# A change to a kernel

A Trainium2 kernel in Tile for eight cores. Each change is traced through the code before it is run; then its result is given, and at the end why.

## The inputs

From the reference program:

~~~python
D_MODEL = 1024
BATCH = 1
SEQ = 256
DEPTH = 1
GRID_W = 64
RET_HEADS = 4
RET_DK = 64
RET_DV = 64
NAT_HEADS = 4
NAT_DIM = 64
NAT_KH = 8
NAT_KW = 16
HGRN_HEADS = 4
HGRN_DK = 64
HGRN_DV = 64
DIFF_HEADS = 4
DIFF_DQK = 64
DIFF_DV = 128
N_BRANCH = 4
CHUNK = 64
Q_BLOCK = 128
N_EXPERTS = 64
TOP_K = 8
N_GROUPS = 8
TOPK_GROUPS = 4
EXPERT_HIDDEN = 256
SHARED_HIDDEN = 256
ROUTED_SCALE = 2.5
MOE_BLOCK = 128
EPS = 1e-5
MASK_VALUE = -1e30
ALPHA = (2.0 * DEPTH) ** 0.25
BETA = (8.0 * DEPTH) ** -0.25
RET_QK = RET_HEADS * RET_DK
RET_V = RET_HEADS * RET_DV
NAT_W = NAT_HEADS * NAT_DIM
HGRN_K = HGRN_HEADS * HGRN_DK
HGRN_V = HGRN_HEADS * HGRN_DV
DIFF_QK = DIFF_HEADS * 2 * DIFF_DQK
DIFF_V = DIFF_HEADS * DIFF_DV
SPLITS = (RET_QK, RET_QK, RET_V, RET_V,
          NAT_W, NAT_W, NAT_W,
          HGRN_K, HGRN_K, HGRN_K, HGRN_V, HGRN_V,
          DIFF_QK, DIFF_QK, DIFF_V)
IN_WIDTH = sum(SPLITS)
kernel_name = 'hybrid_gated_encoder_block'
def setup_float32(seed: int = 0) -> dict:
    key = jax.random.key(0)
    ks = iter(jax.random.split(key, 32))
    nrm = lambda shape, scale: scale * jax.random.normal(next(ks), shape, jnp.float32)
    L, D = DEPTH, D_MODEL
    return {
        'x': nrm((BATCH, SEQ, D), 1.0),
        'ln_in_g': 1.0 + nrm((D,), 0.02),
        'ln_in_b': nrm((D,), 0.02),
        'w_in': nrm((L, D, IN_WIDTH), D ** -0.5),
        'w_gate': nrm((L, D, N_BRANCH * D), D ** -0.5),
        'b_gate': nrm((L, N_BRANCH * D), 0.1),
        'w_br_ret': nrm((L, RET_V, D), RET_V ** -0.5),
        'w_br_nat': nrm((L, NAT_W, D), NAT_W ** -0.5),
        'w_br_hgrn': nrm((L, HGRN_V, D), HGRN_V ** -0.5),
        'w_br_diff': nrm((L, DIFF_V, D), DIFF_V ** -0.5),
        'w_out': nrm((L, D, D), BETA * D ** -0.5),
        'ret_gn': 1.0 + nrm((L, RET_HEADS, RET_DV), 0.02),
        'nat_rpb': nrm((L, NAT_HEADS, 2 * NAT_KH - 1, 2 * NAT_KW - 1), 0.1),
        'hgrn_lb': nrm((L, 2, HGRN_K), 1.0),
        'hgrn_gn': 1.0 + nrm((L, HGRN_HEADS, HGRN_DV), 0.02),
        'diff_lambda': nrm((L, 4, DIFF_DQK), 0.1),
        'diff_subln': 1.0 + nrm((L, DIFF_HEADS, DIFF_DV), 0.02),
        'ln1_g': 1.0 + nrm((L, D), 0.02),
        'ln1_b': nrm((L, D), 0.02),
        'w_router': nrm((L, D, N_EXPERTS), D ** -0.5),
        'router_bias': nrm((L, N_EXPERTS), 0.01),
        'w_e_gate': nrm((L, N_EXPERTS, D, EXPERT_HIDDEN), D ** -0.5),
        'w_e_up': nrm((L, N_EXPERTS, D, EXPERT_HIDDEN), D ** -0.5),
        'w_e_down': nrm((L, N_EXPERTS, EXPERT_HIDDEN, D), BETA * EXPERT_HIDDEN ** -0.5),
        'w_s_gate': nrm((L, D, SHARED_HIDDEN), D ** -0.5),
        'w_s_up': nrm((L, D, SHARED_HIDDEN), D ** -0.5),
        'w_s_down': nrm((L, SHARED_HIDDEN, D), BETA * SHARED_HIDDEN ** -0.5),
        'ln2_g': 1.0 + nrm((L, D), 0.02),
        'ln2_b': nrm((L, D), 0.02),
    }
def setup_float32(seed=0):
    import zlib
    import numpy as np
    out = dict(_drawn_inputs(seed))
    spreads = {}
    factors = {'ret_gn': 3.95,
     'nat_rpb': 3.574,
     'hgrn_gn': 4.619,
     'diff_subln': 3.894,
     'ln2_g': 3.112,
     'ln2_b': 2.739}
    for name, (base, spread) in spreads.items():
        noise = np.random.default_rng([zlib.crc32(name.encode()), seed]).standard_normal(out[name].shape)
        drawn = base * np.exp(spread * noise) if base else spread * noise
        out[name] = jnp.asarray(drawn.astype(out[name].dtype))
    for name, factor in factors.items():
        out[name] = (out[name] * factor).astype(out[name].dtype)
    return out
def setup_inputs():
    return {k: jnp.asarray(v).astype(jnp.bfloat16) for k, v in setup_float32(0).items()}
~~~

## The kernel

This version passes the check below. Parts that the changes do not touch are left out, as marked.

~~~python
import math
from contextlib import ExitStack
import concourse.bass as bass
from concourse import mybir
BF = mybir.dt.bfloat16
F32 = mybir.dt.float32
F16 = mybir.dt.float16
I32 = mybir.dt.int32
U16 = mybir.dt.uint16
AF = mybir.ActivationFunctionType
OP = mybir.AluOpType
AXX = mybir.AxisListType.X
G8 = [list(range(8))]
AX = ("core_a", "core_b", "hbm")
EPS = 1e-5
ALPHA = 2.0 ** 0.25
SL = 64
NB = 256 // SL - 1
NL = 6
SLOTS = [(0, 1024, 64), (256, 1280, 64), (2048, 3072, 128), (2304, 3136, 128), (768, 3584, 128),
         (2816, 3648, 128), (512, 1536, 64), (2560, 4096, 128), (1792, 4160, 128)]
def input_shard_spec():
    e = (None, AX, None, None)
    return {
        "w_e_gate": e, "w_e_up": e, "w_e_down": e,
        "w_br_ret": (None, None, AX), "w_br_nat": (None, None, AX),
        "w_br_hgrn": (None, None, AX), "w_br_diff": (None, None, AX),
        "w_out": (None, AX, None),
        "w_s_gate": (None, None, AX), "w_s_up": (None, None, AX), "w_s_down": (None, AX, None),
    }
def kernel(tc, ins, outs):
    with ExitStack() as st:
        _body(st, tc, ins, outs)
def _body(st, tc, ins, outs):
    nc = tc.nc
    V, A, PE, PL, SP = nc.vector, nc.scalar, nc.tensor, nc.gpsimd, nc.sync
    cp = st.enter_context(tc.sbuf_pool(name="cp", bufs=1))
    wk = st.enter_context(tc.sbuf_pool(name="wk", bufs=2))
    ps = st.enter_context(tc.psum_pool(name="ps", bufs=8))
    def T(shape, dt, name, tag=None):
        return cp.tile(shape, dt, name=name, tag=tag or name)
    def PS(name, dt=F32):
        return ps.tile([128, 512 if dt == F32 else 1024], dt, name=name, tag="ps")
    A.preload_act_table_set("natural_log_exp_and_others")
    pid = nc.partition_id()
    h = pid % 4
    isb = pid // 4
    jj = T([128, 64], I32, "jj")
    ii = T([128, 64], I32, "ii")
    PL.iota(jj[:], [[0, 64]], base=0, channel_multiplier=1)
    PL.iota(ii[:].rearrange("p (a b) -> p a b", a=2), [[0, 2], [1, 32]], base=0, channel_multiplier=0)
    cji = T([128, 64], I32, "cji")
    PL.iota(cji[:], [[1, 64]], base=0, channel_multiplier=0)
    id16 = T([128, 128], F16, "id16")
    idb = T([128, 128], BF, "idb")
    warm = T([128, 256], F16, "warm")
    for i, v in enumerate((id16, idb)):
        V.memset(v[:], 0.0)
        tc.keep_in_program_order(PL.affine_select(out=v[:], in_=v[:], pattern=[[1, 128]], compare_op=OP.not_equal, fill=1.0, base=0, channel_multiplier=-1))
    V.memset(warm[:], 0.0)
    x_sb = T([128, 2, 1024], BF, "x_sb", "pm")
    for t in range(2):
        SP.dma_start(out=x_sb[:, t, :], in_=ins["x"][0, t * 128:(t + 1) * 128, :])
    rows = T([64, 128], BF, "rows")
    V.memset(rows[32:64, :], 0.0)
    A.dma_start(out=rows[0:8, :], in_=ins["ln_in_g"][:].rearrange("(k p) -> k p", p=128))
    A.dma_start(out=rows[8:16, :], in_=ins["ln_in_b"][:].rearrange("(k p) -> k p", p=128))
    xo = T([128, 256], BF, "xo")
    for t in range(2):
        A.dma_start(out=xo[t * 64:(t + 1) * 64, :], in_=ins["x"][0, bass.ds(pid * 16 + t * 128, 16), :].rearrange("pp (q j) -> q pp j", q=4))
    wall = T([128, 8, 6144], BF, "wall")
    weg = lambda e: wall[:, e, 0:2048].rearrange("p (k n) -> p k n", k=8)
    weu = lambda e: wall[:, e, 2048:4096].rearrange("p (k n) -> p k n", k=8)
    wed = lambda e: wall[:, e, 4096:6144].rearrange("p (k n) -> p k n", k=2)
    chain = []
    def bulk(out, in_, depth=4):
        d = SP.dma_start(out=out, in_=in_)
        if len(chain) >= depth:
            tc.add_manual_dep(d.ins, chain[-depth].ins.name,
                              mybir.DependencyInfo(mybir.DependencyClass.Sync, mybir.DependencyReason.DATA),
                              reason="limit the transfers in flight")
        chain.append(d)
# ... lines 83 to 105 left out
    bulk(wo[:], ins["w_out"][0])
    wr = T([128, 8, 64], BF, "wr")
    bulk(wr[:], ins["w_router"][0].rearrange("(k p) n -> p k n", p=128))
    wsg = T([128, 8, 2, 32], BF, "wsg")
    bulk(wsg[:, :, 0, :], ins["w_s_gate"][0].rearrange("(k p) n -> p k n", p=128))
    bulk(wsg[:, :, 1, :], ins["w_s_up"][0].rearrange("(k p) n -> p k n", p=128))
    wsd = T([32, 1024], BF, "wsd")
    bulk(wsd[:], ins["w_s_down"][0])
    def load_expert(e):
        for hf in range(2):
            ks = slice(hf * 4, hf * 4 + 4)
            bulk(weg(e)[:, ks, :], ins["w_e_gate"][0, e].rearrange("(k p) n -> p k n", p=128)[:, ks, :])
            bulk(weu(e)[:, ks, :], ins["w_e_up"][0, e].rearrange("(k p) n -> p k n", p=128)[:, ks, :])
        for hf in range(2):
            bulk(wed(e)[:, hf, :], ins["w_e_down"][0, e].rearrange("(k p) n -> p k n", p=128)[:, hf, :])
# ... lines 121 to 142 left out
    hc = T([128, 3], F32, "hc")
    V.tensor_copy(hc[:].unsqueeze(1), hc4[:, bass.ds(h, 1), :])
    scr = wall[:, 5, :].bitcast(F32)
    dist = scr[:, 0:512].bitcast(I32)
# ... lines 147 to 179 left out
    V.memset(wps[0][:, 0:1], 0.0)
    def keep_warm(n, rhs=None):
        w = wps[0]
        rhs = warm[:] if rhs is None else rhs
        for i in range(n):
            tc.keep_in_program_order(PE.matmul(w[:, 0:256], lhsT=warm[:, 0:128], rhs=rhs, start=True, stop=True))
    thr = T([128, NL - 1], F32, "thr")
    for lv in range(1, NL):
# ... lines 188 to 202 left out
    for t in range(2):
# ... lines 204 to 207 left out
        A.activation(rstd[:, t:t + 1], lnv[:, t:t + 1], AF.Exp, scale=-0.5)
        V.tensor_scalar(xn[:, t, :], x_sb[:, t, :], mv[:, t, 0:1], rstd[:, t:t + 1], op0=OP.subtract, op1=OP.mult)
    cols = T([128, 64], F32, "cols")
    hT = T([128, 8, 256], F16, "hT", "hT")
    where = {0: (0, 0), 1: (0, 1), 2: (0, 2), 3: (0, 3), 4: (2, 0), 5: (1, 0), 6: (1, 1), 7: (1, 2)}
    KO = (0, 5, 1, 2, 6, 3, 7, 4)
    hcol = T([128, 6], F32, "hcol")
    def head_col(i):
        colp2 = PS("colp2", BF)
        PE.transpose(colp2[:, 0:64], rows[:], idb[0:64, 0:64])
        V.tensor_copy(cols[:, 16:64], colp2[:, 16:64])
        if i == 0:
            V.tensor_scalar(hcol[:, 0:1], cols[:, bass.ds(h + 48, 1)], 0.8, None, op0=OP.mult)
        else:
            V.tensor_copy(hcol[:, 1:2], cols[:, bass.ds(h + 52, 1)])
        for b in range(4):
            PL.tensor_scalar(hcol[:, 2 + b:3 + b], cols[:, bass.ds(pid + (16 + b * 8), 1)], -1.0, None, op0=OP.mult)
# ... lines 225 to 230 left out
    def gate_mm(b, ks):
        for k in ks:
            tc.keep_in_program_order(PE.matmul(gps[b // 2][:, (b % 2) * 256:(b % 2 + 1) * 256], lhsT=wgt[:, k, b, :], rhs=hT[:, k, :],
                                               start=(k == 0), stop=(k == 7)))
    def gates(half):
        hb = slice(half * 2, half * 2 + 2)
        lg = scr[:, 2048:3072].rearrange("p (b n) -> p b n", b=4)
        for b in (half * 2, half * 2 + 1):
            A.activation(lg[:, b, :], gps[half][:, (b % 2) * 256:(b % 2 + 1) * 256], AF.Exp, bias=hcol[:, 2 + b:3 + b], scale=-1.0)
        A.activation(lg[:, hb, :], lg[:, hb, :], AF.Ln, bias=1.0)
        return A.activation(gate[:, hb, :], lg[:, hb, :], AF.Exp, scale=-1.0)
    def rms_tail(oall, g_col, out, mult, v):
        osq = wk.tile([128, 256], BF, name="osq", bufs=1)
# ... lines 244 to 246 left out
        rs = wk.tile([128, 256], F32, name="rs", bufs=1)
        if mult is not None:
            tt = wk.tile([128, 256], F32, name="tt", tag="sg2", bufs=1)
            V.scalar_tensor_tensor(tt[:], oall, g_col, mult, op0=OP.mult, op1=OP.mult)
        A.activation(rs[:], msp[:, 0:256], AF.Ln, bias=epst[:])
        A.activation(rs[:], rs[:], AF.Exp, scale=-0.5)
        if mult is None:
            V.scalar_tensor_tensor(out, oall, g_col, rs[:], op0=OP.mult, op1=OP.mult)
        else:
            V.tensor_tensor(out, tt[:], rs[:], op=OP.mult)
    def proj(out, s, n, rhs_of_k):
        for k in KO:
            PE.matmul(out, lhsT=wq[:, k, s:s + n, :].rearrange("p s n -> p (s n)"), rhs=rhs_of_k(k), start=(k == KO[0]), stop=(k == KO[-1]))
    bsel = T([128, 128], F32, "bsel")
    def own_stats(z, after=None):
        s6 = wk.tile([128, 6], F32, name="s6")
        bn = V.bn_stats(s6[:], z)
        if after is not None:
            tc.add_manual_dep(bn.ins, after.ins.name, mybir.DependencyInfo(mybir.DependencyClass.Sync, mybir.DependencyReason.DATA),
                              reason="not ahead of the arms")
        m2 = wk.tile([128, 2], F32, name="m2")
        V.bn_aggr(m2[:], s6[:])
        V.scalar_tensor_tensor(m2[:, 1:2], m2[:, 0:1], m2[:, 0:1], m2[:, 1:2], op0=OP.mult, op1=OP.add)
        return m2
    def own_norm(z, m2, g, b, outs_, warm=0):
        sp = PS("stp")
        tc.keep_in_program_order(PE.matmul(sp[:, 0:2], lhsT=bsel[:], rhs=m2[:], start=True, stop=True))
        keep_warm(warm)
        m3 = wk.tile([128, 2], F32, name="m3")
        V.tensor_copy(m3[:], sp[:, 0:2])
        rs1 = wk.tile([128, 1], F32, name="rs1")
        V.scalar_tensor_tensor(rs1[:], m3[:, 0:1], m3[:, 0:1], m3[:, 1:2], op0=OP.mult, op1=OP.subtract)
        zn = wk.tile([128, 256], F32, name="zn", tag="PQ6", bufs=1)
        A.activation(rs1[:], rs1[:], AF.Ln, bias=epst[:], scale=-1.0)
        V.scalar_tensor_tensor(zn[:], z, m3[:, 0:1], g, op0=OP.subtract, op1=OP.mult)
        A.activation(rs1[:], rs1[:], AF.Exp, scale=-0.5)
        for o in outs_:
            V.scalar_tensor_tensor(o, zn[:], rs1[:], b, op0=OP.mult, op1=OP.add)
        return zn, rs1
    def split16(v, hl):
        V.tensor_copy(hl[0][:], v[:])
        V.tensor_tensor(hl[1][:], v[:], hl[0][:], op=OP.subtract)
    ah = T([128, 256], F32, "ah")
    ahl = [T([128, 256], F16, "ah_hi"), T([128, 256], F16, "ah_lo")]
    def own_in():
        b0 = V.tensor_scalar(bsi[:, 128:129], bsi[:, 128:129], 79, None, op0=OP.bitwise_and)
        bsf = T([128, 129], F32, "bsf")
        V.tensor_copy(bsf[:], bsi[:])
        V.tensor_scalar(bsel[:], bsf[:, 0:128], bsf[:, 128:129], 0.25, op0=OP.is_equal, op1=OP.mult)
        tc.add_manual_dep(b0.ins, after.ins.name, mybir.DependencyInfo(mybir.DependencyClass.Sync, mybir.DependencyReason.DATA),
                          reason="not ahead of the arms")
        return own_stats(xo[:], after)
    def own_in2():
        own_norm(xo[:], own_m2, vecs[:, 0, :], vecs[:, 1, :], [ah[:]], warm=18)
        V.tensor_scalar(ah[:], ah[:], ALPHA, None, op0=OP.mult)
        split16(ah, ahl)
    S32 = T([128, 2, 2, 32], F16, "S32")
    S128 = T([128, 2, 2, 128], F16, "S128")
    SX = T([128, 2, 128], F16, "SX")
# ... lines 306 to 311 left out
    def front(n):
        keep_warm(n)
        colp = PS("colp", BF)
        PE.transpose(colp[:, 0:16], rows[0:16, :], idb[0:16, 0:16])
        V.tensor_copy(cols[:, 0:16], colp[:, 0:16])
        tps = [PS("tpv", F16), PS("tpa", F16), PS("tpw", F16)]
        for t in range(2):
            for k in KO:
                i, c = where[k]
                c0 = c * 256 + t * 128
                PE.transpose(tps[i][:, c0:c0 + 128], xn[:, t, k * 128:(k + 1) * 128], id16[:])
            keep_warm(6 if t == 0 else 4)
        for k in KO:
            i, c = where[k]
            i = tps[i][:, c * 256:c * 256 + 256]
            if k < 5:
                pin(V.tensor_scalar(hT[:, k, :], i, cols[:, k:k + 1], cols[:, 8 + k:9 + k], op0=OP.mult, op1=OP.add))
            else:
                pin(A.activation(hT[:, k, :], i, AF.Identity, bias=cols[:, 8 + k:9 + k], scale=cols[:, k:k + 1]))
        qp = [PS("qp0"), PS("qp1")]
        proj(qp[0][:, 0:256], 2, 2, fwd)
        proj(qp[1][:, 0:256], 4, 2, fwd)
        return qp
    pin = tc.keep_in_program_order
    with tc.If(pid < 4) as arm:
        qp = front(14)
        gt = wk.tile([128, 64], F32, name="gt", bufs=1)
        pin(V.tensor_tensor(gt[:], ii[:], jl[:], op=OP.is_gt))
        xf = wk.tile([128, 64], F32, name="xf", bufs=1)
        V.tensor_copy(xf[:], xr[:])
        V.tensor_tensor(xf[:], xf[:], gt[:], op=OP.mult)
        lm = wk.tile([128, NL, 64], U16, name="lm", bufs=1)
        V.tensor_scalar(lm[:, 0, :], xr[:], 0.0, None, op0=OP.is_equal)
        V.tensor_tensor(lm[:, 1:NL, :], xf[:].unsqueeze(1).to_broadcast([128, NL - 1, 64]),
                        thr[:].unsqueeze(2).to_broadcast([128, NL - 1, 64]), op=OP.is_ge)
        fp = PS("fp")
        proj(fp[0:64, 0:256], 8, 1, fwd)
        proj(fp[64:128, 0:256], 8, 1, rev)
        dm = wall[:, 6, 4096:5120].bitcast(F32)
        ad = scr[:, 512:1024]
        pin(A.activation(ad, dd, AF.Abs, scale=hc[:, 1:2]))
        V.scalar_tensor_tensor(dm, dd, hc[:, 0:1], ad, op0=OP.mult, op1=OP.subtract)
        fe = scr[:, 2048:2816]
        pin(A.activation(fe[0:64, 0:256], qp[0][0:64, 0:256], AF.Exp, scale=-1.0))
        pin(A.activation(fe[64:128, 0:256], _reap(qp[0][64:128, 255:256], [qp[0][64:128, 0:1].ap[0], [-1, 256]]), AF.Exp, scale=-1.0))
        pin(A.activation(fe[:, 256:512], qp[1][:, 0:256], AF.Exp, scale=-1.0))
        pin(A.activation(fe[:, 0:512], fe[:, 0:512], AF.Ln, bias=1.0))
        pin(A.activation(fe[:, 0:512], fe[:, 0:512], AF.Exp, scale=-1.0))
        pin(A.activation(fe[:, 512:768], fp[:, 0:256], AF.Exp, scale=-1.0))
        pin(A.activation(fe[:, 512:768], fe[:, 512:768], AF.Ln, bias=1.0))
        pin(A.activation(fe[:, 512:768], fe[:, 512:768], AF.Exp, scale=-1.0))
        pin(A.activation(dm, dm, AF.Exp, bias=ln8[:]))
        PL.affine_select(out=dm.rearrange("p (a b) -> p a b", a=2), in_=dm.rearrange("p (a b) -> p a b", a=2), pattern=[[-128, 2], [1, 256]],
                         compare_op=OP.not_equal, fill=0.25, base=0, channel_multiplier=-1)
        uu, sg = fe[:, 0:256], fe[:, 256:512]
        q0 = wk.tile([128, 256], F16, name="q0", bufs=1)
        PQ = [wk.tile([128, 2, 256], F16, name=f"PQ{i}", tag=f"PQ{i}", bufs=1) for i in range(8)]
        QL, PR = [p[:, 0, :] for p in PQ], [p[:, 1, :] for p in PQ]
        V.tensor_scalar(QL[0], uu, -1.0, 1.0, op0=OP.mult, op1=OP.add)
        V.tensor_tensor(q0[:], fp[:, 0:256], fe[:, 512:768], op=OP.mult)
        V.tensor_tensor(PR[0], q0[:], uu, op=OP.mult)
# ... lines 373 to 386 left out
        def small_level(lv, K, Q):
            for d in range(2):
                lp = PS(f"lp{d}")
                ln = slice(64 * d, 64 * d + 64)
                for t in range(2):
                    for b in range(4):
                        c0 = t * 128 + b * 32
                        PE.matmul(lp[32 * b:32 * b + 32, t * 32:(t + 1) * 32], lhsT=K[ln, c0:c0 + 32], rhs=Q[ln, c0:c0 + 32],
                                  start=True, stop=True, skip_group_check=True)
                pend.append((d, lv, lp))
        def take(todo):
            for d, lv, lp in todo:
                V.copy_predicated(S32[:, d].rearrange("p t i -> p (t i)"), lm[:, lv, :], lp[:, 0:64])
# ... lines 400 to 404 left out
        for lv in range(8):
            B = 1 << lv
            K, Q = QL[lv], PR[lv]
# ... lines 408 to 411 left out
            elif lv == 5:
                for d in range(2):
# ... lines 414 to 420 left out
                    for m in range(2):
                        (A.copy if d == 0 else V.tensor_copy)(S128[64 * m:64 * m + 32, d, :, 64 * m + 32:64 * m + 64],
                                                              lp[64 * m:64 * m + 32, 0:64].rearrange("p (t i) -> p t i", t=2))
            elif lv == 6:
                for d in range(2):
                    lp = PS(f"lp{d}")
                    ln = slice(64 * d, 64 * d + 64)
                    for t in range(2):
                        PE.matmul(lp[0:64, t * 64:(t + 1) * 64], lhsT=K[ln, t * 128:t * 128 + 64], rhs=Q[ln, t * 128 + 64:t * 128 + 128],
                                  start=True, stop=True, skip_group_check=True)
                    (A.copy if d == 0 else V.tensor_copy)(S128[0:64, d, :, 64:128], lp[0:64, 0:128].rearrange("p (t i) -> p t i", t=2))
            else:
                for d in range(2):
# ... lines 434 to 450 left out
            if lv < 6:
                nt = wk.tile([128, nb], F32, name=f"tot{lv}", bufs=1)
# ... lines 453 to 459 left out
        s16 = wk.tile([128, 512], F16, name="s16", bufs=1)
# ... lines 461 to 478 left out
    with arm.Else():
        qp = front(4)
        cpi = wk.tile([128, 1], I32, name="cpi", bufs=1)
        pin(V.tensor_copy(cpi[:], jj[:, 0:1]))
        V.tensor_scalar(cpi[:], cpi[:], 63, None, op0=OP.bitwise_and)
        cpf = wk.tile([128, 1], F32, name="cpf", bufs=1)
# ... lines 485 to 487 left out
        cjf = wk.tile([128, 64], F32, name="cjf", bufs=1)
        pin(V.tensor_copy(cjf[:], cji[:]))
        V.tensor_scalar(cjf[:], cjf[:], cpf[:], None, op0=OP.subtract)
        c1 = wk.tile([128, 64], F32, name="c1", bufs=1)
        V.tensor_scalar(c1[:], cjf[:], 0.0, None, op0=OP.is_ge)
        cm = wk.tile([128, 64], U16, name="cm", bufs=1)
        V.scalar_tensor_tensor(cm[:], cjf[:], 16.0, c1[:], op0=OP.is_lt, op1=OP.mult)
        r8 = wk.tile([128, 8, 64], BF, name="r8", tag="PQ4", bufs=1)
        pin(A.mul(r8[:], rpb[:].rearrange("p a b c -> p (a b) c"), 8.0))
        V.copy_predicated(nb8[:], cm[:].unsqueeze(1).to_broadcast([128, 8, 64]), r8[:])
        lp_ = wk.tile([128, 2, 64], F32, name="lp_", bufs=1)
        lv4 = lamb[:].rearrange("p (a b c) -> p a b c", a=2, b=2)
        pin(V.tensor_tensor(lp_[:], lv4[:, :, 0, :], lv4[:, :, 1, :], op=OP.mult))
        ls = wk.tile([128, 2], F32, name="ls", bufs=1)
        V.tensor_reduce(ls[:], lp_[:], axis=AXX, op=OP.add)
        A.activation(ls[:], ls[:], AF.Exp)
        lam = wk.tile([128, 1], F32, name="lam", bufs=1)
        V.scalar_tensor_tensor(lam[:], ls[:, 0:1], 0.2, ls[:, 1:2], op0=OP.add, op1=OP.subtract)
        dqk = wk.tile([128, 2, 256], F16, name="dqk", bufs=1)
# ... lines 507 to 533 left out
        mx = wk.tile([128, 3, 2], F32, name="mx", bufs=1)
        rsum = wk.tile([128, 3, 2], F32, name="rsum", bufs=1)
        ex = [wk.tile([128, 2, 256], F16, name=f"ex{m}", tag=f"PQ{m}", bufs=1) for m in range(3)]
        for m in range(3):
            V.tensor_reduce(mx[:, m, :], sc[m][:].rearrange("p (a b) -> p a b", a=2), axis=AXX, op=OP.max)
            V.tensor_scalar(mx[:, m, :], mx[:, m, :], -0.125, None, op0=OP.mult)
            for t in range(2):
                A.activation(ex[m][:, t, :], sc[m][:, t * 256:(t + 1) * 256], AF.Exp, bias=mx[:, m, t:t + 1], scale=0.125,
                             accum_out=rsum[:, m, t:t + 1])
            V.reciprocal(rsum[:, m, :], rsum[:, m, :])
        V.tensor_scalar(rsum[:, 1, :], rsum[:, 1, :], lam[:], None, op0=OP.mult)
        pT = wall[:, 6, 5120:6144].bitcast(F16).rearrange("p (a b c) -> p a b c", a=2, b=2)
        for w, m in enumerate((0, 2)):
            tpp = PS("tpp", F16)
            for t in range(2):
                if m == 0:
                    V.tensor_scalar(ex[1][:, t, :], ex[1][:, t, :], rsum[:, 1, t:t + 1], None, op0=OP.mult)
                    V.scalar_tensor_tensor(ex[0][:, t, :], ex[0][:, t, :], rsum[:, 0, t:t + 1], ex[1][:, t, :], op0=OP.mult, op1=OP.subtract)
                else:
                    V.tensor_scalar(ex[2][:, t, :], ex[2][:, t, :], rsum[:, 2, t:t + 1], None, op0=OP.mult)
                for jt in range(2):
                    PE.transpose(tpp[:, jt * 256 + t * 128:jt * 256 + t * 128 + 128], ex[m][:, t, jt * 128:(jt + 1) * 128], id16[:])
            (V.tensor_copy if w == 0 else A.copy)(pT[:, w, :, :].rearrange("p a b -> p (a b)"), tpp[:, 0:512])
        pv = PS("pv")
        pn = PS("pn")
# ... lines 559 to 567 left out
    with tc.collective(replica_groups=G8, shared_outs=[yall[:]], sems=1) as cc:
# ... lines 569 to 571 left out
        cc.wait_inc(r0, 32, acquire=[yall[:]])
    keep_warm(26)
    after = gates(0)
    gates(1)
# ... lines 576 to 579 left out
    for t in range(2):
        ts = slice(t * 128, t * 128 + 128)
        for c in range(4):
            f, l = c == 0, c == 3
            pin(PE.matmul(mb[t][0][:, 0:128], lhsT=wA[0:64, c, :], rhs=yall[0:64, c, 0, ts], start=f, stop=l, skip_group_check=True))
            pin(PE.matmul(mb[t][1][:, 0:128], lhsT=wA[64:128, c, :], rhs=yall[64:128, c, 0, ts], start=f, stop=l, skip_group_check=True))
        for c in range(4):
            pin(PE.matmul(mb[t][0][:, 128:256], lhsT=wN[:, c, :], rhs=yall[0:64, 4 + c, 1, ts], start=(c == 0), stop=(c == 3), skip_group_check=True))
        for c in range(4):
            pin(PE.matmul(mb[t][1][:, 128:256], lhsT=wD[:, c, :], rhs=yall[:, 4 + c, 0, ts], start=(c == 0), stop=(c == 3), skip_group_check=True))
    keep_warm(6)
    m16 = T([128, 256], F16, "m16")
    def to_owners(name, evac, mid, res):
# ... lines 593 to 603 left out
        for i, v in enumerate(rs_):
            PE.matmul(sm[:, 0:256], lhsT=id16[:], rhs=v, start=(i == 0), stop=(i == len(rs_) - 1))
        return sm
    def evac_m(pm):
        tt_ = lambda *a, **k: tc.keep_in_program_order(V.tensor_tensor(*a, **k))
        for t in range(2):
            ts = slice(t * 128, t * 128 + 128)
            mg = [wk.tile([128, 2, 128], F16, name=f"mg{a}") for a in range(2)]
            for a in range(2):
                tt_(mg[a][:], mb[t][a][:, 0:256].rearrange("p (b n) -> p b n", b=2), gate[:, 2 * a:2 * a + 2, ts], op=OP.mult)
            tt_(mg[0][:], mg[0][:], mg[1][:], op=OP.add)
            tt_(m16[:, ts], mg[0][:, 0, :], mg[0][:, 1, :], op=OP.add)
            for n in range(2):
                pp = PS("pmp")
                PE.matmul(pp[:], lhsT=m16[:, ts], rhs=wo[:, n * 512:(n + 1) * 512], start=True, stop=True)
                (A.copy if (n == 0 or t == 0) else V.tensor_copy)(pm[:, t, n * 512:(n + 1) * 512], pp[:])
    sm = to_owners("1", evac_m, own_in2, ahl)
    h16 = T([128, 256], F16, "h16")
    h1 = T([128, 256], F32, "h1")
    zn1, rs1 = own_norm(sm[:, 0:256], own_stats(sm[:, 0:256]), vecs[:, 2, :], vecs[:, 3, :], [h16[:]])
    iom = T([128, NB + 1, SL], F16, "iom")
    PL.tensor_copy(iom[:], ioi[:])
    htm = T([128, 2, 1024], F16, "htm", "yall")
    with tc.collective(replica_groups=G8, shared_outs=[htm[:]], sems=1) as cc:
        (r,) = cc.sems
        cc.remote_dma_broadcast_einops(htm[:], h16[:], remote_sem=r, repeat="R (t q pp) j -> S (R pp) t (q j)", sizes=dict(t=2, q=4, pp=16))
        cc.wait_inc(r, 16, acquire=[htm[:]])
    top_ = PS("to", F16)
    for jh in range(2):
        PE.transpose(top_[:, jh * 128:(jh + 1) * 128], h16[:, jh * 128:(jh + 1) * 128], id16[:])
    hTo = T([128, 2, 4, 32], F16, "hTo")
    for t in range(2):
        V.tensor_copy(hTo[:, :, :, t * 16:(t + 1) * 16],
                      top_[:, 0:256].rearrange("p (jh t q pp) -> p t jh q pp", jh=2, t=2, q=4)[:, t])
    lgp = PS("lgp")
    for k in range(8):
        PE.matmul(lgp[0:32, 0:64], lhsT=hTo[:, k % 2, k // 2, :], rhs=wr[:, k, :], start=(k == 0), stop=(k == 7))
    keep_warm(16)
    sc_ = T([32, 64], F32, "sc_")
    A.activation(sc_[:], lgp[0:32, 0:64], AF.Exp, scale=-1.0)
    A.activation(sc_[:], sc_[:], AF.Ln, bias=1.0)
    A.activation(sc_[:], sc_[:], AF.Exp, scale=-1.0)
    tc.keep_in_program_order(A.preload_act_table_set("silu_and_others"))
    bi = T([32, 64], F32, "bi")
    V.tensor_tensor(bi[:], sc_[:], rbb[0:32, :], op=OP.add)
    gs = T([32, 8], F32, "gs")
    hi, lo = bi[:].rearrange("p (g e) -> p g e", g=8), None
    for w in (4, 2, 1):
        h2 = T([32, 8, w], F32, f"h2{w}")
        l2 = T([32, 8, w], F32, f"l2{w}")
        V.tensor_tensor(h2[:], hi[:, :, 0:w], hi[:, :, w:2 * w], op=OP.max)
        V.tensor_tensor(l2[:], hi[:, :, 0:w], hi[:, :, w:2 * w], op=OP.min)
        if lo is not None:
            s2 = T([32, 8, w], F32, f"s2{w}")
            V.tensor_tensor(s2[:], lo[:, :, 0:w], lo[:, :, w:2 * w], op=OP.max)
            V.tensor_tensor(l2[:], l2[:], s2[:], op=OP.max)
        hi, lo = h2[:], l2[:]
    V.tensor_tensor(gs[:].unsqueeze(2), hi, lo, op=OP.add)
    pen = T([32, 8], F32, "pen")
    gm8 = T([32, 8], F32, "gm8")
    mk_ = T([32, 64], F32, "mk_")
    t8 = T([32, 8], F32, "t8")
    ws = T([32, 1], F32, "ws")
    V.max(gm8[:], gs[:])
    V.tensor_scalar(pen[:], gs[:], gm8[:, 3:4], -1e30, op0=OP.is_lt, op1=OP.mult)
    V.tensor_tensor(bi[:].rearrange("p (g e) -> p g e", g=8), bi[:].rearrange("p (g e) -> p g e", g=8),
                    pen[:].unsqueeze(2).to_broadcast([32, 8, 8]), op=OP.add)
    V.max(t8[:], bi[:])
    V.scalar_tensor_tensor(mk_[:], bi[:], t8[:, 7:8], sc_[:], op0=OP.is_ge, op1=OP.mult, accum_out=ws[:])
    V.tensor_scalar(ws[:], ws[:], 1e-20, None, op0=OP.add)
    V.reciprocal(ws[:], ws[:])
    cwo = T([32, 64], F16, "cwo")
    tc.keep_in_program_order(V.tensor_scalar(cwo[:], mk_[:], ws[:], 2.5, op0=OP.mult, op1=OP.mult))
    cl16 = T([128, 2, 8], F16, "cl16")
    with tc.collective(replica_groups=G8, shared_outs=[cl16[:]], sems=1) as cc:
        (r,) = cc.sems
        cc.remote_dma_broadcast_einops(cl16[:], cwo[:], remote_sem=r, rearrange="R (t pp) (S e) -> S (R pp) t e", sizes=dict(t=2, e=8))
        cc.wait_inc(r, 16, acquire=[cl16[:]])
    pin(V.scalar_tensor_tensor(h1[:], zn1[:], rs1[:], vecs[:, 3, :], op0=OP.mult, op1=OP.add))
    V.tensor_scalar(h1[:], h1[:], ALPHA, None, op0=OP.mult)
    h1l = [T([128, 256], F16, "h1_hi"), T([128, 256], F16, "h1_lo")]
    split16(h1, h1l)
    hTb = T([128, 8, 256], F16, "hTb")
    for e in range(2):
        tq = PS("tq", F16)
        for k in range(4):
            for t in range(2):
                kk = k * 2 + e
                PE.transpose(tq[:, k * 256 + t * 128:k * 256 + t * 128 + 128], htm[:, t, kk * 128:(kk + 1) * 128], id16[:])
        for c in range(2):
            A.copy(hTb[:].rearrange("p (c k e) n -> p e c k n", e=2, c=2)[:, e, c], tq[:, c * 512:(c + 1) * 512].rearrange("p (k n) -> p k n", k=2))
    hk = lambda k: hTb[:, k, :]
    D = [[PS(f"D{t}{n}") for n in range(2)] for t in range(2)]
    sgp = PS("gps")
    for u in range(2):
        for k in range(8):
            PE.matmul(sgp[0:32, u * 256:(u + 1) * 256], lhsT=wsg[:, k, u, :], rhs=hk(k), start=(k == 0), stop=(k == 7))
    keep_warm(10)
    ssl = wk.tile([32, 256], F16, name="ssl", bufs=1)
    A.activation(ssl[:], sgp[0:32, 0:256], AF.Silu)
    shid = wk.tile([32, 256], F16, name="shid", bufs=1)
    pin(V.tensor_tensor(shid[:], sgp[0:32, 256:512], ssl[:], op=OP.mult))
    def shared_down():
        for t in range(2):
            for n in range(2):
                PE.matmul(D[t][n][:], lhsT=shid[:, t * 128:(t + 1) * 128], rhs=wsd[:, n * 512:(n + 1) * 512],
                          start=True, stop=False, skip_group_check=True)
    msk = T([128, 2, 8], F16, "msk")
    V.tensor_scalar(msk[:], cl16[:], 0.0, None, op0=OP.is_gt)
    pp_ = PS("pp_")
    pin(PE.matmul(pp_[:, 0:8], lhsT=tri[:], rhs=msk[:, 0, :], start=True, stop=True, skip_group_check=True))
    PE.matmul(pp_[:, 8:16], lhsT=one16[:], rhs=msk[:, 0, :], start=True, stop=False, skip_group_check=True)
    PE.matmul(pp_[:, 8:16], lhsT=tri[:], rhs=msk[:, 1, :], start=False, stop=True, skip_group_check=True)
    PE.matmul(pp_[:, 16:24], lhsT=one16[:], rhs=msk[:, 0, :], start=True, stop=False, skip_group_check=True)
    PE.matmul(pp_[:, 16:24], lhsT=one16[:], rhs=msk[:, 1, :], start=False, stop=True, skip_group_check=True)
    pos = T([128, 2, 8], F16, "pos")
    V.scalar_tensor_tensor(pos[:].rearrange("p t e -> p (t e)"), msk[:].rearrange("p t e -> p (t e)"), -1000.0, pp_[:, 0:16], op0=OP.mult, op1=OP.add)
    P = T([128, 2, 8, SL], F16, "P")
    for hf in range(2):
        es = slice(4 * hf, 4 * hf + 4)
        for t in range(2):
            V.tensor_tensor(P[:, t, es, :], iom[:, 0, :].unsqueeze(1).to_broadcast([128, 4, SL]),
                            pos[:, t, es].unsqueeze(2).to_broadcast([128, 4, SL]), op=OP.is_equal)
    cnt = T([1, 8 * NB], F32, "cnt")
    top = T([1, 8], F32, "top")
    flg = T([1, 4], F32, "flg")
    idx = T([1, 8], mybir.dt.uint32, "idx")
    flgi = T([1, 4], I32, "flgi")
    cnti = T([1, 8 * NB], I32, "cnti")
    def counts():
        V.tensor_copy(cnt[:, 0:8], pp_[0:1, 16:24])
        V.max(top[:], cnt[:, 0:8])
        V.max_index(out=idx[:], in_max=top[:], in_values=cnt[:, 0:8])
        V.tensor_scalar(flg[:, 0:1], idx[:, 0:1], 1.0, None, op0=OP.mult)
        V.scalar_tensor_tensor(flg[:, 1:2], top[:, 0:1], float(-SL), top[:, 1:2], op0=OP.add, op1=OP.max)
        V.tensor_copy(flgi[:, 0:2], flg[:, 0:2])
        for i in range(NB - 1, 0, -1):
            V.tensor_scalar(cnt[:, 8 * i:8 * i + 8], cnt[:, 0:8], float(-SL * (i + 1)), None, op0=OP.add)
        V.tensor_scalar(flg[:, 2:3], flg[:, 0:1], -1000.0, None, op0=OP.add)
        V.tensor_scalar(cnt[:, 0:8], cnt[:, 0:8], float(-SL), None, op0=OP.add)
        oh = T([1, 8], F32, "oh")
        V.tensor_scalar(oh[:], iom[0:1, 0, 0:8], flg[:, 2:3], -1000.0, op0=OP.is_equal, op1=OP.mult)
        V.tensor_tensor(cnt[:, 0:8], cnt[:, 0:8], oh[:], op=OP.add)
        V.tensor_scalar(cnt[:], cnt[:], 0.0, None, op0=OP.max)
        V.tensor_copy(cnti[:], cnt[:])
    xg = T([128, 2, 8, 4 * SL], F16, "xg")
    wsl = T([128, 4], F32, "wsl")
    PT = T([128, 4, 2, 128], F16, "PT")
    def gather(hf):
        for k2 in range(4):
            gp_ = PS("gps")
            for kk in range(2):
                k = k2 * 2 + kk
                for t in range(2):
                    PE.matmul(gp_[:, kk * 4 * SL:(kk + 1) * 4 * SL], lhsT=htm[:, t, k * 128:(k + 1) * 128],
                              rhs=P[:, t, 4 * hf:4 * hf + 4, :].rearrange("p e s -> p (e s)"), start=(t == 0), stop=(t == 1))
            (A.copy if k2 % 2 == 0 else V.tensor_copy)(xg[:, hf, 2 * k2:2 * k2 + 2, :].rearrange("p k n -> p (k n)"), gp_[:, 0:8 * SL])
    def slots_back():
        wp = PS("wp")
# ... lines 763 to 770 left out
        for p in range(4):
            for t in range(2):
                PE.transpose(tp2[0:2 * SL, (p * 2 + t) * 128:(p * 2 + t + 1) * 128], P[:, t, 2 * p:2 * p + 2, :].rearrange("p e s -> p (e s)"), id16[:])
        A.copy(PT[0:2 * SL].rearrange("p a b c -> p (a b c)"), tp2[0:2 * SL, :])
    hids, ys = {}, {}
    def gate_up(p):
        gu = PS("gu")
        for u, w in enumerate((weg, weu)):
            for i in range(2):
                e = 2 * p + i
                for ht in range(2):
                    c0 = u * 4 * SL + i * 2 * SL + ht * SL
                    for k in range(8):
                        PE.matmul(gu[:, c0:c0 + SL], lhsT=w(e)[:, k, ht * 128:(ht + 1) * 128], rhs=xg[:, p // 2, k, (e % 4) * SL:(e % 4) * SL + SL],
                                  start=(k == 0), stop=(k == 7))
        sl = wk.tile([128, 4 * SL], F32, name="sl", tag=f"PQ{p % 2}", bufs=1)
        A.activation(sl[:], gu[:, 0:4 * SL], AF.Silu)
        hids[p] = wk.tile([128, 2, 2, SL], F16, name="hid", tag=f"PQ{2 + p % 2}", bufs=1)
        V.tensor_tensor(hids[p][:].rearrange("p a b c -> p (a b c)"), gu[:, 4 * SL:8 * SL], sl[:], op=OP.mult)
    def down(p):
        ys[p] = wk.tile([128, 1024], F16, name="y", tag=f"y{p % 2}", bufs=1)
        for n in range(2):
            yp = PS("yp")
            for ht in range(2):
                for i in range(2):
                    PE.matmul(yp[SL * i:SL * i + SL, :], lhsT=hids[p][:, i, ht, :], rhs=wed(2 * p + i)[:, ht, n * 512:(n + 1) * 512],
                              start=(ht == 0), stop=(ht == 1), skip_group_check=True)
            if n == 0:
                V.tensor_scalar(ys[p][0:2 * SL, 0:512], yp[0:2 * SL, :], wsl[0:2 * SL, p:p + 1], None, op0=OP.mult)
            else:
                A.activation(ys[p][0:2 * SL, 512:1024], yp[0:2 * SL, :], AF.Copy, scale=wsl[0:2 * SL, p:p + 1])
    def scatter(p, last):
        for t in range(2):
            for n in range(2):
                PE.matmul(D[t][n][:], lhsT=PT[0:2 * SL, p, t, :], rhs=ys[p][0:2 * SL, n * 512:(n + 1) * 512], start=False, stop=last, skip_group_check=True)
    def extra_steps(e, blk, wt=None):
        X = {}
        W = lambda a, b: wall[:, bass.ds(e, 1), a:b].rearrange("p a n -> p (a n)") if wt is None else wt[a // 2048][:, a % 2048:a % 2048 + b - a]
        def w1(shape, dt, name):
            return wk.tile(shape, dt, name=name, bufs=1)
        def pick():
            P2 = X["P2"] = w1([128, 2, SL], F16, "P2")
            io = iom[:, bass.ds(blk, 1), :].rearrange("p a s -> p (a s)")
            V.tensor_tensor(P2[:], io.unsqueeze(1).to_broadcast([128, 2, SL]), pos[:, :, bass.ds(e, 1)].to_broadcast([128, 2, SL]), op=OP.is_equal)
            X["c2"] = w1([128, 2], F16, "c2")
            V.tensor_copy(X["c2"][:].unsqueeze(2), cl16[:, :, bass.ds(e, 1)])
        def fetch():
            P2 = X["P2"]
            gx = PS("gps")
            for k in range(8):
                for t in range(2):
                    PE.matmul(gx[:, k * SL:(k + 1) * SL], lhsT=htm[:, t, k * 128:(k + 1) * 128], rhs=P2[:, t, :], start=(t == 0), stop=(t == 1))
            X["xg"] = w1([128, 8, SL], F16, "xg2")
            V.tensor_copy(X["xg"][:].rearrange("p a b -> p (a b)"), gx[:, 0:8 * SL])
            tp3 = PS("tp3", F16)
            for t in range(2):
                PE.transpose(tp3[0:SL, t * 128:(t + 1) * 128], P2[:, t, :], id16[:])
            X["PT"] = w1([SL, 256], F16, "PT2")
            A.copy(X["PT"][:], tp3[0:SL, 0:256])
            wp2 = PS("wp2")
            for t in range(2):
                PE.matmul(wp2[0:SL, 0:1], lhsT=P2[:, t, :], rhs=X["c2"][:, t:t + 1], start=(t == 0), stop=(t == 1))
            X["ws"] = w1([SL, 1], F32, "ws2")
            V.tensor_copy(X["ws"][:], wp2[0:SL, 0:1])
        def gu():
            g_ = PS("gu")
            for u in range(2):
                for ht in range(2):
                    c0 = u * 2 * SL + ht * SL
                    for k in range(8):
                        o0 = u * 2048 + k * 256 + ht * 128
                        PE.matmul(g_[:, c0:c0 + SL], lhsT=W(o0, o0 + 128), rhs=X["xg"][:, k, :],
                                  start=(k == 0), stop=(k == 7))
            sl = w1([128, 2 * SL], F32, "sl2")
            A.activation(sl[:], g_[:, 0:2 * SL], AF.Silu)
            X["hid"] = w1([128, 2, SL], F16, "hid2")
            V.tensor_tensor(X["hid"][:].rearrange("p a b -> p (a b)"), g_[:, 2 * SL:4 * SL], sl[:], op=OP.mult)
        def dn():
            y2 = X["y"] = w1([SL, 1024], F16, "y2")
            for n in range(2):
                yp = PS("yp")
                for ht in range(2):
                    o0 = 4096 + ht * 1024 + n * 512
                    PE.matmul(yp[0:SL, :], lhsT=X["hid"][:, ht, :], rhs=W(o0, o0 + 512),
                              start=(ht == 0), stop=(ht == 1))
                if n == 0:
                    V.tensor_scalar(y2[:, 0:512], yp[0:SL, :], X["ws"][:], None, op0=OP.mult)
                else:
                    A.activation(y2[:, 512:1024], yp[0:SL, :], AF.Copy, scale=X["ws"][:])
        def back():
            for t in range(2):
                for n in range(2):
                    PE.matmul(D[t][n][:], lhsT=X["PT"][:, t * 128:(t + 1) * 128], rhs=X["y"][:, n * 512:(n + 1) * 512], start=False, stop=False, skip_group_check=True)
        return pick, fetch, gu, dn, back
    gather(0)
    gather(1)
# ... lines 867 to 870 left out
    for tag, n in (("hT", "w_e_gate"), ("hTb", "w_e_up"), ("pm", "w_e_down")):
        wx.append(T([128, 2048], BF, "wx_" + tag, tag))
        bulk(wx[-1][:].rearrange("p (k n) -> p k n", n=1024 if tag == "pm" else 256),
             ins[n][0, bass.ds(e1, 1)].rearrange("o (k p) n -> p (o k) n", p=128))
    pick, fetch, gu1, dn1, back1 = extra_steps(e1, 1, wx)
    gate_up(0)
    shared_down()
    slots_back()
    pick()
    gate_up(1)
    down(0)
    fetch()
    scatter(0, False)
    down(1)
    gate_up(2)
    scatter(1, False)
    down(2)
    gate_up(3)
    scatter(2, False)
    gu1()
    down(3)
    dn1()
    back1()
    with tc.If(left > SL):
        with tc.For_i(0, 8 * NB) as u:
            cu = nc.values_load(cnti[0:1, bass.ds(u, 1)], min_val=0, max_val=256)
            with tc.If(cu > 0):
                for f in extra_steps(u % 8, u // 8 + 1):
                    f()
    scatter(3, True)
    def evac_f(pm):
        for t in range(2):
            for n in range(2):
                (V.tensor_copy if n == 0 else A.copy)(pm[:, t, n * 512:(n + 1) * 512], D[t][n][:])
        tc.keep_in_program_order(A.preload_act_table_set("natural_log_exp_and_others"))
    def keep_warm2():
        wps[0] = PS("w1")
        keep_warm(14)
    sm2 = to_owners("2", evac_f, keep_warm2, h1l)
    ov = T([128, 256], BF, "ov")
    own_norm(sm2[:, 0:256], own_stats(sm2[:, 0:256]), vecs[:, 4, :], vecs[:, 5, :], [ov[:]])
    oa = T([128, 2, 1024], BF, "oa", "hT")
    with tc.collective(replica_groups=G8, shared_outs=[oa[:]], sems=1) as cc:
        (r,) = cc.sems
        cc.remote_dma_broadcast_einops(oa[:], ov[:], remote_sem=r, repeat="R (t q pp) j -> S (R pp) t (q j)", sizes=dict(t=2, q=4, pp=16))
        cc.wait_inc(r, 16, acquire=[oa[:]])
    SP.dma_start(out=outs[0][0].rearrange("(t p) d -> p t d", p=128), in_=oa[:])
def _reap(ap, dims):
    return bass.AP(tensor=ap.tensor, offset=ap.offset, ap=[list(d) for d in dims], runtime_checks=ap.runtime_checks)
~~~

## The check

Each version is built for the chip and then run in the instruction-level simulator with its race detector on. The run must end, and the outputs must be finite and agree with the reference within bounds. A version can fail by a data race, a semaphore race, a deadlock, NaN or inf, wrong values, a read of memory that it has not written, or a refusal by the build. The simulator fills memory that was never written with NaN and refuses most reads of bytes that still belong to an earlier tile. Tile gives a tile its slot at its first write; tiles of one tag take their slots in the order in which the code first writes them, while other ready work may be reordered; a deadlock over slots is found when the kernel is built. The race detector takes semaphore waits and drains, with what follows from them, as order. Queue order serves between TensorE's matmuls and transposes, except in the row-tile case below; on another engine it does not order a compute instruction's write after an earlier compute instruction's read, whatever the distance. It also counts as data races, when nothing orders them, two engines on one PSUM bank and 32-partition quadrant, reads included; two matmuls from different row tiles of one tiling mode into one bank and quadrant; and two Pool instructions in which different Q7 cores both read or both write the same 16 partitions, the cores being counted from each operand's start partition. A wait on an engine's compute instruction covers its earlier compute instructions. Most reads of SBUF or PSUM bytes last written under another tensor's name are refused, padding included.

## Change 1, to the kernel above

~~~diff
--- before.py
+++ after.py
@@ -58,6 +58,7 @@
         V.memset(v[:], 0.0)
         tc.keep_in_program_order(PL.affine_select(out=v[:], in_=v[:], pattern=[[1, 128]], compare_op=OP.not_equal, fill=1.0, base=0, channel_multiplier=-1))
     V.memset(warm[:], 0.0)
+    pin = tc.keep_in_program_order
     x_sb = T([128, 2, 1024], BF, "x_sb", "pm")
     for t in range(2):
         SP.dma_start(out=x_sb[:, t, :], in_=ins["x"][0, t * 128:(t + 1) * 128, :])
@@ -272,13 +273,11 @@
         sp = PS("stp")
         tc.keep_in_program_order(PE.matmul(sp[:, 0:2], lhsT=bsel[:], rhs=m2[:], start=True, stop=True))
         keep_warm(warm)
-        m3 = wk.tile([128, 2], F32, name="m3")
-        V.tensor_copy(m3[:], sp[:, 0:2])
         rs1 = wk.tile([128, 1], F32, name="rs1")
-        V.scalar_tensor_tensor(rs1[:], m3[:, 0:1], m3[:, 0:1], m3[:, 1:2], op0=OP.mult, op1=OP.subtract)
+        pin(V.tensor_scalar(rs1[:], sp[:, 0:1], sp[:, 0:1], sp[:, 1:2], op0=OP.mult, op1=OP.subtract))
         zn = wk.tile([128, 256], F32, name="zn", tag="PQ6", bufs=1)
         A.activation(rs1[:], rs1[:], AF.Ln, bias=epst[:], scale=-1.0)
-        V.scalar_tensor_tensor(zn[:], z, m3[:, 0:1], g, op0=OP.subtract, op1=OP.mult)
+        pin(V.scalar_tensor_tensor(zn[:], z, sp[:, 0:1], g, op0=OP.subtract, op1=OP.mult))
         A.activation(rs1[:], rs1[:], AF.Exp, scale=-0.5)
         for o in outs_:
             V.scalar_tensor_tensor(o, zn[:], rs1[:], b, op0=OP.mult, op1=OP.add)
@@ -332,7 +331,6 @@
         proj(qp[0][:, 0:256], 2, 2, fwd)
         proj(qp[1][:, 0:256], 4, 2, fwd)
         return qp
-    pin = tc.keep_in_program_order
     with tc.If(pid < 4) as arm:
         qp = front(14)
         gt = wk.tile([128, 64], F32, name="gt", bufs=1)
@@ -628,17 +626,19 @@
         (r,) = cc.sems
         cc.remote_dma_broadcast_einops(htm[:], h16[:], remote_sem=r, repeat="R (t q pp) j -> S (R pp) t (q j)", sizes=dict(t=2, q=4, pp=16))
         cc.wait_inc(r, 16, acquire=[htm[:]])
+    keep_warm(9)
     top_ = PS("to", F16)
     for jh in range(2):
-        PE.transpose(top_[:, jh * 128:(jh + 1) * 128], h16[:, jh * 128:(jh + 1) * 128], id16[:])
+        pin(PE.transpose(top_[:, jh * 128:(jh + 1) * 128], h16[:, jh * 128:(jh + 1) * 128], id16[:]))
+    keep_warm(3)
     hTo = T([128, 2, 4, 32], F16, "hTo")
     for t in range(2):
         V.tensor_copy(hTo[:, :, :, t * 16:(t + 1) * 16],
                       top_[:, 0:256].rearrange("p (jh t q pp) -> p t jh q pp", jh=2, t=2, q=4)[:, t])
     lgp = PS("lgp")
     for k in range(8):
-        PE.matmul(lgp[0:32, 0:64], lhsT=hTo[:, k % 2, k // 2, :], rhs=wr[:, k, :], start=(k == 0), stop=(k == 7))
-    keep_warm(16)
+        pin(PE.matmul(lgp[0:32, 0:64], lhsT=hTo[:, k % 2, k // 2, :], rhs=wr[:, k, :], start=(k == 0), stop=(k == 7)))
+    keep_warm(13)
     sc_ = T([32, 64], F32, "sc_")
     A.activation(sc_[:], lgp[0:32, 0:64], AF.Exp, scale=-1.0)
     A.activation(sc_[:], sc_[:], AF.Ln, bias=1.0)
@@ -646,19 +646,11 @@
     tc.keep_in_program_order(A.preload_act_table_set("silu_and_others"))
     bi = T([32, 64], F32, "bi")
     V.tensor_tensor(bi[:], sc_[:], rbb[0:32, :], op=OP.add)
+    g8 = T([32, 8, 8], F32, "g8")
+    for g in range(8):
+        V.max(g8[:, g, :], bi[:, g * 8:(g + 1) * 8])
     gs = T([32, 8], F32, "gs")
-    hi, lo = bi[:].rearrange("p (g e) -> p g e", g=8), None
-    for w in (4, 2, 1):
-        h2 = T([32, 8, w], F32, f"h2{w}")
-        l2 = T([32, 8, w], F32, f"l2{w}")
-        V.tensor_tensor(h2[:], hi[:, :, 0:w], hi[:, :, w:2 * w], op=OP.max)
-        V.tensor_tensor(l2[:], hi[:, :, 0:w], hi[:, :, w:2 * w], op=OP.min)
-        if lo is not None:
-            s2 = T([32, 8, w], F32, f"s2{w}")
-            V.tensor_tensor(s2[:], lo[:, :, 0:w], lo[:, :, w:2 * w], op=OP.max)
-            V.tensor_tensor(l2[:], l2[:], s2[:], op=OP.max)
-        hi, lo = h2[:], l2[:]
-    V.tensor_tensor(gs[:].unsqueeze(2), hi, lo, op=OP.add)
+    V.tensor_tensor(gs[:], g8[:, :, 0], g8[:, :, 1], op=OP.add)
     pen = T([32, 8], F32, "pen")
     gm8 = T([32, 8], F32, "gm8")
     mk_ = T([32, 64], F32, "mk_")
@@ -671,9 +663,9 @@
     V.max(t8[:], bi[:])
     V.scalar_tensor_tensor(mk_[:], bi[:], t8[:, 7:8], sc_[:], op0=OP.is_ge, op1=OP.mult, accum_out=ws[:])
     V.tensor_scalar(ws[:], ws[:], 1e-20, None, op0=OP.add)
+    cwo = T([32, 64], F16, "cwo")
     V.reciprocal(ws[:], ws[:])
-    cwo = T([32, 64], F16, "cwo")
-    tc.keep_in_program_order(V.tensor_scalar(cwo[:], mk_[:], ws[:], 2.5, op0=OP.mult, op1=OP.mult))
+    pin(V.tensor_scalar(cwo[:], mk_[:], ws[:], 2.5, op0=OP.mult, op1=OP.mult))
     cl16 = T([128, 2, 8], F16, "cl16")
     with tc.collective(replica_groups=G8, shared_outs=[cl16[:]], sems=1) as cc:
         (r,) = cc.sems
@@ -693,16 +685,14 @@
         for c in range(2):
             A.copy(hTb[:].rearrange("p (c k e) n -> p e c k n", e=2, c=2)[:, e, c], tq[:, c * 512:(c + 1) * 512].rearrange("p (k n) -> p k n", k=2))
     hk = lambda k: hTb[:, k, :]
-    D = [[PS(f"D{t}{n}") for n in range(2)] for t in range(2)]
     sgp = PS("gps")
-    for u in range(2):
-        for k in range(8):
-            PE.matmul(sgp[0:32, u * 256:(u + 1) * 256], lhsT=wsg[:, k, u, :], rhs=hk(k), start=(k == 0), stop=(k == 7))
-    keep_warm(10)
+    for k in (0, 2, 4, 6, 1, 3, 5, 7):
+        pin(PE.matmul(sgp[0:64, 0:256], lhsT=wsg[:, k, :, :].rearrange("p u n -> p (u n)"), rhs=hk(k), start=(k == 0), stop=(k == 7)))
     ssl = wk.tile([32, 256], F16, name="ssl", bufs=1)
     A.activation(ssl[:], sgp[0:32, 0:256], AF.Silu)
     shid = wk.tile([32, 256], F16, name="shid", bufs=1)
-    pin(V.tensor_tensor(shid[:], sgp[0:32, 256:512], ssl[:], op=OP.mult))
+    pin(V.tensor_tensor(shid[:], sgp[32:64, 0:256], ssl[:], op=OP.mult))
+    D = [[PS(f"D{t}{n}") for n in range(2)] for t in range(2)]
     def shared_down():
         for t in range(2):
             for n in range(2):
@@ -807,7 +797,7 @@
         X = {}
         W = lambda a, b: wall[:, bass.ds(e, 1), a:b].rearrange("p a n -> p (a n)") if wt is None else wt[a // 2048][:, a % 2048:a % 2048 + b - a]
         def w1(shape, dt, name):
-            return wk.tile(shape, dt, name=name, bufs=1)
+            return wk.tile(shape, dt, name=name, tag=name + ("" if wt is None else "s"), bufs=1)
         def pick():
             P2 = X["P2"] = w1([128, 2, SL], F16, "P2")
             io = iom[:, bass.ds(blk, 1), :].rearrange("p a s -> p (a s)")
@@ -885,18 +875,18 @@
     gate_up(2)
     scatter(1, False)
     down(2)
+    gu1()
     gate_up(3)
     scatter(2, False)
-    gu1()
-    down(3)
     dn1()
-    back1()
     with tc.If(left > SL):
         with tc.For_i(0, 8 * NB) as u:
             cu = nc.values_load(cnti[0:1, bass.ds(u, 1)], min_val=0, max_val=256)
             with tc.If(cu > 0):
                 for f in extra_steps(u % 8, u // 8 + 1):
                     f()
+    down(3)
+    back1()
     scatter(3, True)
     def evac_f(pm):
         for t in range(2):
~~~

### Trace

1. Hunks in diff order.
   - `pin` is bound near the top instead of just before the arms.
   - `own_norm` drops `m3`; two pinned Vector instructions read PSUM tile `sp` directly.
   - `keep_warm(9)` and `keep_warm(3)` are added around the `top_` transposes, which are pinned. The `lgp` matmuls are pinned, and 16 becomes 13.
   - The max/min tree becomes eight `V.max` into `g8` [32,8,8] and one add of columns 0 and 1.
   - The `cwo` tile() call moves one line.
   - The shared expert becomes one 64-row group in `sgp[0:64, 0:256]`, `keep_warm(10)` goes, and the `D` tile() calls move.
   - `w1` gains tags ending in "s" for the `wt` case.
   - `gu1()` moves ahead of `gate_up(3)`; `down(3)` and `back1()` move behind the loop.

2. `pin`. `own_norm` is a closure over `_body`, and `pin = tc.keep_in_program_order` now runs before any call of it. `pin` still names the same method for the arms. Nothing printed rebinds it.

3. `own_norm` arithmetic. `pin(V.tensor_scalar(rs1[:], sp[:, 0:1], sp[:, 0:1], sp[:, 1:2], op0=OP.mult, op1=OP.subtract))` gives mean·mean − E[z²], the negative variance. `A.activation(rs1, ..., AF.Ln, bias=epst[:], scale=-1.0)` then takes ln(var+eps), as before.
   Is the operand set legal? The Trainium skill (PSUM) says that a Vector instruction may take one tensor input from PSUM and that pointer scalars do not count. In the first instruction the sole tensor input is `sp[:, 0:1]`. In the second, `z` is `xo` in SBUF or `sm[:, 0:256]` or `sm2[:, 0:256]` in PSUM, the scalar is `sp[:, 0:1]`, and `g` is a slice of `vecs`. With `sm` or `sm2`, that is one PSUM tensor and one pointer scalar. The writer of `vecs` is among left-out lines; its slices already served as the in1 operand. Both scalars in the first instruction are F32, so they share a dtype.

4. Bank hazards from the longer life of `sp`. Can PE touch its bank while Vector reads it? `keep_warm(warm)` writes `wps[0]`, another live tile, and each PS tile is one 2 KiB bank: 512·4 or 1024·2 bytes. `sp` is released only after the `zn` instruction. `sm` and `sp` are read by one instruction on one engine. ACT touches only `rs1` and `epst` here. No two engines share the bank at once.
   Slots during the third call: `sm2`, `stp`, `w1`, plus earlier tiles already evacuated, well within eight.

5. Can the new pins form a cycle? The pinned Vector instructions depend on the `stp` matmul, pinned earlier in code. That matmul needs `m2` from earlier `bn_aggr`, and `keep_warm` needs only `warm`. Every edge points back in code order. In `own_in2` the call is reached through `to_owners`, partly left out, but the pinned order is the written one.

6. Router PE work. `keep_warm(9)` uses `wps[0]`; its last use is now `keep_warm(13)`, while `keep_warm2` later binds a new tile. The pinned transposes read `h16`, written by the preceding `own_norm`. The `lgp` matmuls need `hTo`, written by two Vector copies whose source `top_` comes from transposes earlier in the same pinned PE order. All three streams follow program order, so tag "ps" still gets `to` and then `lgp`. The warm matmuls are `start=True, stop=True` on a bank nobody reads.

7. Group score. The tree kept the largest and second largest of eight, then added them. Now `V.max(g8[:, g, :], bi[:, g*8:(g+1)*8])`: g=0 reads 0..7, g=3 reads 24..31, g=7 reads 56..63. Does the instruction give a sorted eight? The passing lines fix that: `gm8[:, 3:4]` serves as the fourth largest and `t8[:, 7:8]` as the eighth, and here too the input has at least eight values (`gs` has exactly 8). Columns 0 and 1 are the top two, ties included. `g8[:, :, 0]` is [32,8], as `gs` is. All 64 columns of `g8` are written before the add. `bi` is later updated in place by Vector through `pen`, which depends on `gs`, hence on all eight reads.

8. Shared expert shape. `wsg` is [128,8,2,32]; `wsg[:, k, :, :]` flattened is 64 contiguous columns, 0..31 gate and 32..63 up. Thus the output has gate in partitions 0–31 and up in 32–63, 256 columns. First trip k=0 has start, middle trip k=6 neither, last k=7 stop: the order (0,2,4,6,1,3,5,7) begins and ends on the flagged values. Evens come from e=0 and odds from e=1, each evacuated by `A.copy` to `hTb` before its matmul. One group fills quadrants 0 and 1, and `first_mm` clears both.

9. The `shid` read. `V.tensor_tensor(shid[:], sgp[32:64, 0:256], ssl[:], op=OP.mult)` has in0 at PSUM partition 32 and in1 at SBUF partition 0. Is that a refused pair? The Trainium skill (VectorE) puts the refusal and the hang on two SBUF inputs in different quadrants; here only one input is in SBUF, so neither applies. The output goes to partitions 0–31, lane for lane: up row n meets gate row n. ACT reads quadrant 0 and finishes `ssl` before Vector starts, by data dependence. `shid` keeps shape [32,256], as `shared_down` uses it.

10. `D`. Slots are taken at first write, which is still in `shared_down()`, after `gate_up(0)`. Moving tile() calls alters no slot.

11. Tags in `w1`. Between `dn1()` and `back1()` the tiles `X["PT"]` and `X["y"]` now live across the loop. Would the loop's `PT2` and `y2` with bufs=1 wait for a release that follows them? With `tag=name + "s"` for `wt` given, the static set uses `PT2s` and `y2s`, the loop `PT2` and `y2`. No shared slot remains, so no cycle there.
    Added bytes per partition: P2 256, c2 32, xg2 1024, PT2 512, ws2 32, sl2 512, hid2 256, y2 2048, in all 4672; `g8` adds 256. Removed: tree tiles 128+128+64+64+32+32+64+32 = 544, and two `m3` buffers of 32 padded. Growth is about 4.2 KiB. The total needs left-out tiles; the printed large ones (`wall` 98304, `xg` 8192, PQ 8192 and others) do not reach near 208 KiB.

12. Order of the expert tail. `gu1()` needs `X["xg"]` from `fetch()` and the `wx` DMAs, both earlier. `dn1()` needs `hid2s` from `gu1()`. `hids[3]` on PQ3 and `PT` live through the loop, and loop tags name neither. `ys[3]` takes `y1` after `scatter(1)`. In the loop PSUM holds four `D` banks; `gu`, `yp` and the rest before it are already evacuated by instructions that need nothing later, leaving four slots for gps, tp3, wp2, gu and yp in turn.
    `back1()` and the loop's `back` both use start=False on `D`, as does `scatter(3, True)`, which remains last. Sums commute, and the `D` bits were set by `shared_down`. TensorE queue order covers these writes; K=64 at row 0 and K=128 are different tiling modes, not different row tiles of one.

13. Later reuse of tags: `oa` on "hT" follows `gu1` in code; "pm" has its last printed `wx` reader in `dn1`, ahead of `evac_f`. The counts and `left` are untouched, so block 1 of `e1` is still done once.

14. Weighing. No fault follows from the printed lines. The riskiest new access is `X["PT"]`/`X["y"]` read by `back1()` after the loop, closed by `tag=name + ("" if wt is None else "s")`; next is `sgp[32:64]` against `ssl`, closed by one input being in PSUM. The residue is the unformed space total. The forecast is a pass.

Verdict before the run: it passes the check (chance of passing: 83 in 100).

### Result

The version passed the check.

## Why change 1 passed

A near version deadlocked:

~~~text
concourse.bass_interp.DeadlockException: Deadlock detected!
Tile PT2_1909 (needed by I-1855, BassTileConditionalBlock from kernel.py::881) is waiting for a slot of tag 'PT2' (without tag= or offset=, a tile's tag is its name) of pool 'wk' (bufs=1); all of that tag's slots are held by PT2_1626.
If the tiles on a line above must be live at the same time, raise bufs= for their tag or give some of them another tag.
~~~

From that version to this one:

~~~diff
--- before.py
+++ after.py
@@ -275,5 +275,5 @@
         keep_warm(warm)
         rs1 = wk.tile([128, 1], F32, name="rs1")
-        pin(V.scalar_tensor_tensor(rs1[:], sp[:, 0:1], sp[:, 0:1], sp[:, 1:2], op0=OP.mult, op1=OP.subtract))
+        pin(V.tensor_scalar(rs1[:], sp[:, 0:1], sp[:, 0:1], sp[:, 1:2], op0=OP.mult, op1=OP.subtract))
         zn = wk.tile([128, 256], F32, name="zn", tag="PQ6", bufs=1)
         A.activation(rs1[:], rs1[:], AF.Ln, bias=epst[:], scale=-1.0)
@@ -665,5 +665,6 @@
     V.tensor_scalar(ws[:], ws[:], 1e-20, None, op0=OP.add)
     cwo = T([32, 64], F16, "cwo")
-    tc.keep_in_program_order(V.tensor_scalar(cwo[:], mk_[:], 2.5, ws[:], op0=OP.mult, op1=OP.divide))
+    V.reciprocal(ws[:], ws[:])
+    pin(V.tensor_scalar(cwo[:], mk_[:], ws[:], 2.5, op0=OP.mult, op1=OP.mult))
     cl16 = T([128, 2, 8], F16, "cl16")
     with tc.collective(replica_groups=G8, shared_outs=[cl16[:]], sems=1) as cc:
@@ -797,5 +798,5 @@
         W = lambda a, b: wall[:, bass.ds(e, 1), a:b].rearrange("p a n -> p (a n)") if wt is None else wt[a // 2048][:, a % 2048:a % 2048 + b - a]
         def w1(shape, dt, name):
-            return wk.tile(shape, dt, name=name, bufs=1)
+            return wk.tile(shape, dt, name=name, tag=name + ("" if wt is None else "s"), bufs=1)
         def pick():
             P2 = X["P2"] = w1([128, 2, SL], F16, "P2")
~~~

The place most easily broken is the move of `back1()` behind `with tc.If(left > SL):`. `fetch()` fills `X["PT"]` and `dn1()` fills `X["y"]` ahead of that block. `back1()` reads both after it, so both tiles stay live across it. Inside the block `extra_steps(u % 8, u // 8 + 1)` creates tiles of the same names with `bufs=1`.

`w1` keeps this right with `tag=name + ("" if wt is None else "s")`. The static call passes `wx`, so its tiles take `PT2s` and `y2s`; the loop's take `PT2` and `y2`.

The near version had `return wk.tile(shape, dt, name=name, bufs=1)`, which puts the static tile and the loop's tile of each name on one tag. Its message says that `PT2_1909`, needed by the `BassTileConditionalBlock` I-1855, waits for the one slot, held by `PT2_1626`. In the printed code only `fetch` makes a `PT2`, once ahead of the block and once inside it, so that holder is the static tile: its release waits for `back1()`, which stands behind the block that waits for the slot. The other two hunks of the diff create no tile of these tags and move no reader of one. `y2` is shared in the same way, though the message does not name it.

In the kernel before the change the same untagged line stood, but `back1()` came directly after `dn1()`, so its last read preceded the block. The rule, one slot per tag at `bufs=1` until release, comes from the message; Tile's scheduling of an `If` as one unit agrees with it. What the passing version does on a chip was not run.

The trace in hindsight. The forecast was right. Step 11 decided it: it asked whether the loop's `PT2` and `y2` would wait for a release behind them, and closed on the suffix in `w1`, the line the near version lacks. Its sums recount: 4672 bytes for the second set, 256 for `g8`, 544 for the removed tree tiles. Step 3 left the writer of `vecs`, step 5 `to_owners` and step 11 the space total to left-out lines. The pass settles that the space total fits, and that the `sp` scalars and `sgp[32:64, 0:256]` against `ssl` are accepted by build and simulator; the chip is not settled by it.

To carry over. When a read is moved behind a conditional block or loop that creates tiles through the same helper, check for each tile now live across the block that the block's tiles do not share its `bufs=1` tag.
